# A change to a kernel

A Trainium2 kernel in Tile. Each change is traced through the code before it is run; then its result is given, and at the end why.

## The inputs

From the reference program:

~~~python
D_MODEL = 1024
BATCH = 1
SEQ = 1024
DEPTH = 2
CTX_LEN = 256
GRID_W = 64
N_MIXERS = 4
MLP_HIDDEN = 4 * D_MODEL
N_MOD = 6
NORM_EPS = 1e-6
NEG_INF = -1e30
ATTN_HEADS = 16
ATTN_KV_HEADS = 4
ATTN_GROUP = ATTN_HEADS // ATTN_KV_HEADS
HEAD_DIM = D_MODEL // ATTN_HEADS
WINDOW = 128
ATTN_BLOCK = 128
ROPE_BASE = 10000.0
ROPE_AXIS_DIM = HEAD_DIM // 2
ROPE_FREQS = ROPE_AXIS_DIM // 2
GLA_HEADS = 4
GLA_KEY_DIM = D_MODEL // 2
GLA_VAL_DIM = D_MODEL
GLA_DK = GLA_KEY_DIM // GLA_HEADS
GLA_DV = GLA_VAL_DIM // GLA_HEADS
GLA_GATE_RANK = 16
GLA_TAU = 16.0
SCAN_CHUNK = 64
RWKV_HEAD_SIZE = 64
RWKV_HEADS = D_MODEL // RWKV_HEAD_SIZE
RWKV_DECAY_RANK = 64
RWKV_AAA_RANK = 64
RWKV_GATE_RANK = 128
RWKV_LN_EPS = 64e-5
L2_EPS = 1e-12
HGRN_EXPAND = 128
HGRN_HEADS = D_MODEL // HGRN_EXPAND
HGRN_FORGET_DIM = HGRN_HEADS * HGRN_EXPAND
HGRN_IN_DIM = D_MODEL // HGRN_HEADS
N_ATTN_LAYERS = (DEPTH + 3) // N_MIXERS
N_GLA_LAYERS = (DEPTH + 2) // N_MIXERS
~~~

The reference program's inputs, by name, type and shape:

~~~text
x: float32 [1, 1024, 1024]
c: float32 [1, 1024]
ctx: float32 [1, 256, 1024]
c_ctx: float32 [1024]
w_mod: float32 [2, 1024, 6144]
b_mod: float32 [2, 6144]
g_pre_mix: float32 [2, 1024]
g_post_mix: float32 [2, 1024]
g_pre_mlp: float32 [2, 1024]
g_post_mlp: float32 [2, 1024]
w_mlp_in: float32 [2, 1024, 4096]
w_mlp_out: float32 [2, 4096, 1024]
attn_w_qkv: float32 [1, 1024, 1536]
attn_w_o: float32 [1, 1024, 1024]
attn_sink: float32 [1, 16]
gla_w_in: float32 [1, 1024, 3072]
gla_w_gate_down: float32 [1, 2, 1024, 16]
gla_w_gate_up: float32 [1, 2, 16, 512]
gla_gate_bias: float32 [1, 2, 512]
gla_g_norm: float32 [1, 256]
gla_w_o: float32 [1, 1024, 1024]
rwkv_mix: float32 [0, 6, 1024]
rwkv_w_rkv: float32 [0, 3, 1024, 1024]
rwkv_w0: float32 [0, 2, 1024]
rwkv_w_down: float32 [0, 2, 1024, 64]
rwkv_w_up: float32 [0, 2, 64, 1024]
rwkv_a0: float32 [0, 2, 1024]
rwkv_a_down: float32 [0, 2, 1024, 64]
rwkv_a_up: float32 [0, 2, 64, 1024]
rwkv_g_down: float32 [0, 1024, 128]
rwkv_g_up: float32 [0, 128, 1024]
rwkv_k_k: float32 [0, 1024]
rwkv_k_a: float32 [0, 1024]
rwkv_r_k: float32 [0, 16, 64]
rwkv_ln_w: float32 [0, 1024]
rwkv_ln_b: float32 [0, 1024]
rwkv_w_o: float32 [0, 1024, 1024]
hgrn_w_in: float32 [0, 1024, 3072]
hgrn_w_f: float32 [0, 2, 1024, 1024]
hgrn_lb: float32 [2, 1024]
hgrn_g_norm: float32 [0, 128]
hgrn_w_o: float32 [0, 1024, 1024]
~~~

## The kernel

This version passes the check below. Parts that the changes do not touch are left out, as marked.

~~~python
import math
from contextlib import ExitStack
import numpy as np
import concourse.bass as bass
import concourse.tile as tile
from concourse import mybir
from concourse.masks import make_identity
F32 = mybir.dt.float32
F32R = mybir.dt.float32r
AF = mybir.ActivationFunctionType
ALU = mybir.AluOpType
PSUM = bass.MemoryType.PSUM
DRAM = bass.MemoryType.DRAM
P = 128
D = 1024
KT = D // P
SEQ = 1024
CTX = 256
NC_T = CTX // P
NL_T = SEQ // P
NT = NC_T + NL_T
HID = 4096
HEADS = 16
KVH = 4
HD = 64
GRID_W = 64
EPS = 1e-6
BIG = 1e30
GH = 4
DK = 128
DV = 256
RANK = 16
TAU = 16.0
SLOTS = 45
LAG_T = 3
LAG_O = 4
class Acts:
    def __init__(self, kb, groups):
        self.kb, self.groups = kb, groups
        self.at = {i: (g, n) for g, grp in enumerate(groups) for n, i in enumerate(grp)}
        self.slots = [None] * len(groups)
    def alloc(self, g):
        if self.slots[g] is None:
            w = P * len(self.groups[g])
            per = 1024 // w
            self.slots[g] = [
                [self.kb.u((P, per, w), F32R, f"a{part}") for _ in range(KT // per)] for part in "hl"
            ]
        return self.slots[g]
    def pieces(self, i):
        g, n = self.at[i]
        sl = self.alloc(g)
        per = KT // len(sl[0])
        ts = slice(P * n, P * (n + 1))
        return [(per * j, per * (j + 1), sl[0][j][:, :, ts], sl[1][j][:, :, ts]) for j in range(len(sl[0]))]
    def group(self, g, k):
        sl = self.slots[g]
        per = KT // len(sl[0])
        return tuple(sl[part][k // per][:, k % per, :] for part in range(2))
    def tile(self, i, k):
        g, n = self.at[i]
        return tuple(a[:, P * n : P * (n + 1)] for a in self.group(g, k))
class Weights:
    def __init__(self, one):
        self.one, self.got = one, []
    def load(self, n=1):
        for _ in range(min(n, KT - len(self.got))):
            self.got.append(self.one(len(self.got)))
    def __getitem__(self, k):
        self.load(k + 1 - len(self.got))
        return self.got[k]
class Backbone:
    def __init__(self, es, tc, t, out):
        self.tc, self.nc, self.t, self.out = tc, tc.nc, t, out
        self.n = 0
        self.cp = es.enter_context(tc.tile_pool(name="cp", bufs=1))
        self.sm = es.enter_context(tc.tile_pool(name="sm", bufs=4))
        self.up = es.enter_context(tc.tile_pool(name="up", bufs=SLOTS))
        self.hp = es.enter_context(tc.tile_pool(name="hp", bufs=6))
        self.pp = es.enter_context(tc.tile_pool(name="pp", bufs=1, space=PSUM))
        self.dp = es.enter_context(tc.tile_pool(name="dp", bufs=1, space=DRAM))
    def nm(self, s):
        self.n += 1
        return f"{s}_{self.n}"
    def u(self, shape=(P, 1024), dt=F32, s="u"):
        free = int(np.prod(shape[1:]))
        tl = self.up.tile([P, 1024], dt, tag="u", name=self.nm(s))
        if len(shape) == 3:
            return tl[:, :free].rearrange("p (a b) -> p a b", a=shape[1])
        return tl[:, :free]
    def half(self, s="h", dt=F32):
        return self.hp.tile([P, 512], dt, tag="half", name=self.nm(s))
    def small(self, w, s="sm"):
        return self.sm.tile([P, w], F32, tag=f"s{w}", name=self.nm(s), bufs=12 if w == 2 else 6)
    def const(self, shape, s, dt=F32, tag=None):
        return self.cp.tile(list(shape), dt, tag=tag or s, name=s)
    def ps2(self, s="s"):
        return self.pp.tile([P, 1024], F32, tag="s", name=self.nm(s), bufs=2)
    def ps1(self, s="b"):
        return self.pp.tile([P, 512], F32, tag="b", name=self.nm(s), bufs=4)
    def split(self, src, hi, lo):
        self.nc.scalar.copy(hi, src)
        self.nc.vector.tensor_tensor(lo, src, hi.bitcast(F32), op=ALU.subtract)
    def weight(self, srcs, s="w"):
        raw = self.u(s=s + "r")
        for sl, ap in srcs:
            dst = raw[sl] if not callable(sl) else sl(raw)
            self.nc.sync.dma_start(dst, ap)
        hi, lo = self.u(dt=F32R, s=s + "h"), self.u(dt=F32R, s=s + "l")
        self.split(raw, hi, lo)
        return hi, lo
    def mm3(self, out, a, b, start, stop):
        mm = self.nc.tensor.matmul
        mm(out, a[0], b[0], start=start, stop=False)
        mm(out, a[0], b[1], start=False, stop=False)
        mm(out, a[1], b[0], start=False, stop=stop)
    def rms(self, x, junk):
        ss = self.small(1, "ss")
        self.nc.scalar.activation(junk, x, AF.Square, accum_out=ss)
        return self.rstd(ss, 1, 1.0 / D)
    def rstd(self, ss, w, inv_n):
        nc = self.nc
        r = self.small(w, "rs")
        nc.gpsimd.tensor_scalar(r, ss, inv_n, EPS, ALU.mult, ALU.add)
        nc.gpsimd.tensor_tensor(r, r, self.mhalf[:, :w], op=ALU.pow)
        return r
    def consts(self):
        nc, t = self.nc, self.t
        nc.scalar.preload_act_table_set("natural_log_exp_and_others")
        self.ident = self.const([P, P], "ident")
        make_identity(nc, self.ident)
        self.mhalf = self.const([P, 4], "mhalf")
        nc.gpsimd.memset(self.mhalf, -0.5)
        crow = self.half("crow")[:16, :P]
        nc.sync.dma_start(crow[0:8, :], t["c"].rearrange("o (k p) -> (o k) p", p=P))
        nc.sync.dma_start(crow[8:16, :], t["c_ctx"].rearrange("(k p) -> k p", p=P))
        self.xs = [self.x_in(0), self.x_in(1)]
        rows = self.half("rows")[:40, :P]
        nc.sync.dma_start(rows[0:16, :], t["g_pre_mix"].rearrange("l (k p) -> (l k) p", p=P))
        brows = self.half("brows")[:96, :P]
        nc.sync.dma_start(brows, t["b_mod"].rearrange("l (k p) -> (l k) p", p=P))
        nc.sync.dma_start(rows[16:32, :], t["g_pre_mlp"].rearrange("l (k p) -> (l k) p", p=P))
        nc.sync.dma_start(rows[32:40, :], t["gla_gate_bias"].rearrange("o d (k p) -> (o d k) p", p=P))
        sg = self.half("sg")[:16, :P]
        nc.scalar.activation(sg, crow, AF.Exp, scale=-1.0)
        nc.vector.tensor_scalar(sg, sg, 1.0, None, ALU.add)
        nc.vector.reciprocal(sg, sg)
        nc.vector.tensor_mul(crow, crow, sg)
        pc = self.ps1()
        nc.tensor.transpose(pc[:, 0:16], crow, self.ident[:16, :16])
        nc.tensor.transpose(pc[:, 16:56], rows, self.ident[:40, :40])
        nc.tensor.transpose(pc[:, 56:152], brows, self.ident[:96, :96])
        self.cT = self.const([P, 2 * KT + 30], "cT")
        nc.gpsimd.memset(self.cT, 0.0)
        nc.vector.tensor_copy(
            self.cT[:, : 2 * KT].rearrange("p (k s) -> p k s", s=2), pc[:, 0:16].rearrange("p (s k) -> p k s", s=2)
        )
        self.cols = self.const([P, 40], "cols")
        nc.vector.tensor_copy(self.cols, pc[:, 16:56])
        self.bcol = self.const([P, 2, 48], "bcol")
        nc.vector.tensor_copy(self.bcol, pc[:, 56:152].rearrange("p (l c) -> p l c", l=2))
    def mod_start(self, l, g):
        nc, t = self.nc, self.t
        st = {"l": l, "g": g, "k": 0, "ps": self.ps1("mod")}
        if g:
            j0, key = ((0, "g_post_mix"), (2, "g_post_mlp"))[g - 1]
            for n, src in (("brow", t["b_mod"][l : l + 1, 2048 * g + 512 * j0 :]), ("gp", t[key][l : l + 1])):
                rows = self.half(n)
                nc.gpsimd.memset(rows, 0.0)
                for j in range(2):
                    r = 32 * (j0 + j)
                    one = src[:, 512 * j : 512 * (j + 1)]
                    nc.sync.dma_start(rows[r : r + 2, :], one.rearrange("o n -> (o n)").partition_broadcast(2))
                st[n] = rows
        return st
    def mod_step(self, st):
        nc = self.nc
        k, g, l = st["k"], st["g"], st["l"]
        wm = []
        for h in range(2):
            raw = self.u(s="wm")
            c0 = 2048 * g + 1024 * h
            nc.sync.dma_start(raw, self.t["w_mod"][l, P * k : P * (k + 1), c0 : c0 + 1024])
            wm.append(raw)
        for j in range(4):
            nc.tensor.matmul(
                st["ps"][32 * j : 32 * (j + 1), :],
                self.cT[:, 2 * k : 2 * k + 32],
                wm[j // 2][:, 512 * (j % 2) : 512 * (j % 2 + 1)],
                start=(k == 0),
                stop=(k == KT - 1),
                tile_position=(0, 32 * j),
            )
        st["k"] += 1
        if st["k"] == KT:
            self.mod_end(st)
    def mod_end(self, st):
        nc, t = self.nc, self.t
        l, g = st["l"], st["g"]
        m = self.half("mod")
        nc.scalar.copy(m, st["ps"])
        pc = self.ps1("modT")
        for c in range(4):
            nc.tensor.transpose(pc[:, P * c : P * (c + 1)], m[:, P * c : P * (c + 1)], self.ident)
        mt = self.const([P, 4, 4, 2], f"mt{l}{g}")
        bias = self.bcol[:, l, 16 * g : 16 * (g + 1)].rearrange("p (j c) -> p j c", j=4)
        nc.vector.tensor_tensor(
            mt, pc.rearrange("p (c j s) -> p j c s", c=4, j=4)[:, :, :, 0:2],
            bias.unsqueeze(3).to_broadcast([P, 4, 4, 2]), op=ALU.add,
        )
        self.mt[l, g] = mt
        if g:
            gm = self.const([P, 512], f"gm{g}")
            nc.gpsimd.tensor_tensor(gm, m, st["brow"], op=ALU.add)
            nc.gpsimd.tensor_tensor(gm, gm, st["gp"], op=ALU.mult)
            self.gm[l, g] = gm
        if g == 0:
            self.pre[l, 0] = self.modcols(l, 0, mt[:, 0:2], mt[:, 2:4])
        if g == 2:
            self.pre[l, 1] = self.modcols(l, 1, self.mt[l, 1][:, 2:4], mt[:, 0:2])
    def mod_first(self):
        nc = self.nc
        G, S = (self.const([P, 2, KT], f"{n}00") for n in "GS")
        self.pre[0, 0] = G, S
        b1 = self.const([P, KT], "b1")
        nc.vector.tensor_scalar(b1, self.bcol[:, 0, 8:16], 1.0, None, ALU.add)
        w = self.t["w_mod"][0].rearrange("(k p) n -> p k n", p=P)
        def load(c):
            wm = [self.u((P, KT, P), s="wm") for _ in range(2)]
            for j in range(2):
                nc.sync.dma_start(wm[j], w[:, :, D * j + P * c : D * j + P * (c + 1)])
            return wm
        def step(c, wm):
            ps = self.ps1("mod")
            for k in range(KT):
                for j in range(2):
                    nc.tensor.matmul(
                        ps[32 * j : 32 * (j + 1), :P], self.cT[:, 2 * k : 2 * k + 32], wm[j][:, k, :],
                        start=(k == 0), stop=(k == KT - 1), tile_position=(0, 32 * j),
                    )
            m = self.half("mod")[:64, :P]
            nc.scalar.copy(m, ps[:64, :P])
            return m
        def turn(c, m):
            pc = self.ps1("modT")[:, :64]
            nc.tensor.transpose(pc, m, self.ident[:64, :64])
            nc.vector.tensor_scalar(G[:, :, c], pc[:, 32:34], b1[:, c : c + 1], self.cols[:, c : c + 1], ALU.add, ALU.mult)
            nc.vector.tensor_scalar(S[:, :, c], pc[:, 0:2], self.bcol[:, 0, c : c + 1], None, ALU.add)
        return load, step, turn
    def modcols(self, l, which, shift, scale):
        nc = self.nc
        G = self.const([P, 2, KT], f"G{l}{which}")
        S = self.const([P, 2, KT], f"S{l}{which}")
        c0 = 16 * which + 8 * l
        gcol = self.cols[:, c0 : c0 + 8]
        for s in range(2):
            sc = scale.rearrange("p j c s -> p s (j c)")[:, s, :]
            nc.vector.scalar_tensor_tensor(G[:, s, :], sc, 1.0, gcol, ALU.add, ALU.mult)
            nc.vector.tensor_copy(S[:, s, :], shift.rearrange("p j c s -> p s (j c)")[:, s, :])
        return G, S
    def gate_rows(self, l, which, s):
        nc = self.nc
        gm = self.gm[l, 1 + which]
        row = self.u(s="grow")
        for j in range(2):
            r = 32 * (2 * which + j) + s
            pb = self.ps1("grow")
            nc.tensor.matmul(pb, self.ident[:, r : r + 1].to_broadcast([P, P]), gm, start=True, stop=True)
            nc.scalar.copy(row[:, 512 * j : 512 * (j + 1)], pb)
        return row
    def normed(self, x, junk=None):
        nc = self.nc
        xn = self.u(s="xn") if junk is None else x
        if junk is not None:
            x3 = x.rearrange("p (a b) -> p a b", a=junk.shape[1])
        r = self.rms(x, xn) if junk is None else self.rms(x3, junk)
        nc.vector.tensor_scalar(xn, x, r, None, ALU.mult)
        return xn
    def modulated(self, xn, l, which, s, dst):
        nc = self.nc
        G, S = self.pre[l, which]
        for q in range(2):
            pt = self.ps1("xt")
            for k in range(4):
                kk = 4 * q + k
                nc.tensor.transpose(pt[:, P * k : P * (k + 1)], xn[:, P * kk : P * (kk + 1)], self.ident)
            h = self.half("h").rearrange("p (k t) -> p k t", k=4)
            for k in range(4):
                kk = 4 * q + k
                src = pt[:, P * k : P * (k + 1)]
                sc, sh = G[:, s, kk : kk + 1], S[:, s, kk : kk + 1]
                if k % 2 == 0:
                    nc.scalar.activation(h[:, k, :], src, AF.Identity, scale=sc, bias=sh)
                else:
                    nc.vector.tensor_scalar(h[:, k, :], src, sc, sh, ALU.mult, ALU.add)
            for k0, k1, hi, lo in dst:
                a, b = max(k0, 4 * q), min(k1, 4 * q + 4)
                if a < b:
                    self.split(h[:, a - 4 * q : b - 4 * q, :], hi[:, a - k0 : b - k0, :], lo[:, a - k0 : b - k0, :])
    def post_norm(self, y, x, grow):
        nc = self.nc
        r = self.rms(y, self.junk)
        o = self.u(s="xo")
        nc.vector.tensor_tensor(o, y, grow, op=ALU.mult)
        nc.vector.scalar_tensor_tensor(o, o, r, x, ALU.mult, ALU.add)
        return o
    def x_in(self, i):
        t = self.t
        x = self.u(s="x")
        src = t["ctx"][0, P * i : P * (i + 1), :] if i < NC_T else t["x"][0, P * (i - NC_T) : P * (i - NC_T + 1), :]
        self.nc.sync.dma_start(x, src)
        return x
# ... lines 313 to 333 left out
    def qkv_weights(self, k):
        w = self.t["attn_w_qkv"][0]
        self.wq.append(self.weight([(slice(None), w[P * k : P * (k + 1), 0:1024])], "wq"))
        if k % 2 == 0:
            src = w[P * k : P * (k + 2), 1024:1536].rearrange("(a p) n -> p a n", p=P)
            hi, lo = self.weight([(lambda r: r.rearrange("p (a n) -> p a n", a=2), src)], "wkv")
            for a in range(2):
                self.wkv.append((hi[:, 512 * a : 512 * (a + 1)], lo[:, 512 * a : 512 * (a + 1)]))
    def qkv_mm(self, h, i, k, pq, pkv):
        a, wq = h.tile(i, k), self.wq[k]
        for n in range(2):
            sl = slice(512 * n, 512 * (n + 1))
            self.mm3(pq[:, sl], a, (wq[0][:, sl], wq[1][:, sl]), k == 0, k == KT - 1)
        self.mm3(pkv, a, self.wkv[k], k == 0, k == KT - 1)
    def first_tiles(self, xs, h, pre):
        nc = self.nc
        load, step, turn = self.mod_first()
        self.wq, self.wkv = [], []
        wm = [load(0)]
# ... lines 353 to 363 left out
        G, S = self.pre[0, 0]
        def operand(k):
            t = self.half("h")[:, : 2 * P]
            nc.vector.tensor_scalar(t, xT[k // 4][:, k % 4, :], G[:, 1, k : k + 1], S[:, 1, k : k + 1], ALU.mult, ALU.add)
            self.split(t, *h.group(0, k))
# ... lines 369 to 389 left out
    def qkv_tile(self, i, h):
        pq, pkv = self.ps2("q"), self.ps1("kv")
        for k in range(KT):
            self.qkv_mm(h, i, k, pq, pkv)
        self.qkv_out(i, pq, pkv)
    def qkv_out(self, i, pq, pkv):
        nc = self.nc
        q = self.u(s="q")
        nc.scalar.activation(q, pq, AF.Copy, scale=-(HD**-0.5))
        if i % 2 == 0:
            self.kv[i // 2] = self.u((P, 2, 512), s="kv")
        kv = self.kv[i // 2][:, i % 2, :]
        nc.scalar.copy(kv, pkv)
        self.q[i] = q
    def rotary(self, i):
        if i >= NC_T:
            self.rotate(self.kv[i // 2][:, i % 2, 0:256], 4, i - NC_T)
            self.rotate(self.q[i], 16, i - NC_T)
    def keys(self, i):
        nc = self.nc
        st = {}
        def double():
            st["two"] = self.half("k2")
            src = self.kv[i // 2][:, i % 2, 0:256].rearrange("p (g d) -> p g d", g=KVH)
            two = st["two"].rearrange("p (g c d) -> p g c d", g=KVH, c=2)
            for c in range(2):
                nc.gpsimd.tensor_scalar(two[:, :, c, :], src, 1.0, 0.0, ALU.mult, ALU.add)
        def turn():
            pt = self.ps1("kt")
            for g in range(KVH):
                nc.tensor.transpose(pt[:, P * g : P * (g + 1)], st["two"][:, P * g : P * (g + 1)], self.ident)
            st["kt"] = self.half("kt")
            nc.scalar.copy(st["kt"], pt)
# ... lines 423 to 441 left out
        st = {}
        halves = (slice(0, 64), slice(64, 128))
        def turn():
            pt = self.ps1("qt")
            for c in range(4):
                j = 4 * g + c
                nc.tensor.transpose(pt[:, P * c : P * (c + 1)], self.q[i][:, P * j : P * (j + 1)], self.ident)
            st["pt"] = pt.rearrange("p (c t) -> p c t", c=4)
            qs[i, g] = self.u((P, 8, P), F32R, s="qs")
            st["q2"] = qs[i, g].rearrange("p (c b) t -> p c b t", b=2)
            for b in range(2):
                nc.scalar.copy(st["q2"][halves[b], :, b, :], st["pt"][halves[b]])
        def low(b):
            q2 = st["q2"]
            nc.vector.tensor_tensor(
                q2[halves[1 - b], :, b, :], st["pt"][halves[b]], q2[halves[b], :, b, :].bitcast(F32), op=ALU.subtract
            )
        return [turn, lambda: low(0), lambda: low(1)]
    def rotate(self, x, nh, b):
        nc = self.nc
        w = 32 * nh
        def half(ap, i):
            v = ap.rearrange("p (g two f) -> p g two f", two=2, f=16)[:, :, i, :]
            return v.rearrange("p (h a) f -> p h a f", a=2)
        def tab(c):
            v = self.rope[:, c, b, :].rearrange("p (a f) -> p a f", a=2)
            return v.unsqueeze(1).to_broadcast([P, nh, 2, 16])
        def tmp(tt):
            return tt.rearrange("p (h a f) -> p h a f", a=2, f=16)
# ... lines 471 to 479 left out
    def block(self, i):
        if i < NC_T:
            return 0, 0, CTX, self.mask[:, 384:640], list(range(NC_T))
        b = i - NC_T
        k0, k1 = max(b - 1, 0), min(b + 2, NL_T)
        nloc = P * (k1 - k0)
        if b == NL_T - 1:
            mask = self.mask.rearrange("p (a k) -> p a k", a=2)[:, :, 0:256]
        else:
            mask = self.mask[:, 384 - nloc : 640]
        return k0, k1, nloc + CTX, mask, [NC_T + k for k in range(k0, k1)] + list(range(NC_T))
    def scores(self, i, p, i4, qs):
        nc = self.nc
        k0, k1, w, mask, _ = self.block(i)
        off = 768 - w
        ps = [self.ps2("sc") for _ in range(2)]
# ... lines 496 to 505 left out
        def like(ap):
            return ap if len(mask.shape) == 2 else ap.rearrange("p (a k) -> p a k", a=2)
        c0 = 8 * p + 2 * i4
        nm, sums, den = self.small(2, "nm"), self.small(2, "sum"), self.small(2, "den")
        probs = []
        st = {"probs": probs, "nm": nm, "sums": sums, "den": den, "c0": c0}
# ... lines 512 to 524 left out
    def divided(self, st):
        nc = self.nc
        den, probs = st["den"], st["probs"]
        nc.vector.reciprocal(den, den)
        for e in range(2):
            nc.gpsimd.tensor_scalar(probs[e], probs[e], den[:, e : e + 1], 0.0, ALU.mult, ALU.add)
# ... lines 531 to 538 left out
        res = {}
# ... lines 540 to 552 left out
    def values(self, i, p, i4, pT):
# ... lines 554 to 568 left out
        if i4 == 3:
            if p == 0:
                self.oT[i] = self.u((P, 8, P), s="oT")
            nc.scalar.copy(self.oT[i][:, 4 * p : 4 * (p + 1), :], po.rearrange("p (a b) -> p a b", a=4))
    def attention(self, steps, weights, o_ready):
        self.kl = [[self.u(dt=F32R, s="kl") for _ in range(KVH)] for _ in range(2)]
        pairs = [(i, p, i4) for i in range(NT) for p in range(2) for i4 in range(4)]
# ... lines 576 to 579 left out
        for t in range(len(pairs) + LAG_O):
# ... lines 581 to 583 left out
            if 1 <= t <= len(pairs):
                self.divided(probs[t - 1])
            if t >= LAG_T and t - LAG_T < len(pairs):
                pT[t - LAG_T] = self.turned(pairs[t - LAG_T][0], probs.pop(t - LAG_T)["probs"])
            if t >= LAG_O:
                self.values(*pairs[t - LAG_O], pT.pop(t - LAG_O))
            if t < len(pairs) and i4 == 0:
                nxt = (i, 1) if p == 0 else (i + 1, 0)
                q = self.queries(qs, *nxt) if nxt[0] < NT else []
                key = i + 2 if i >= NC_T else NC_T + 1
                k = self.keys(key) if (p == 1 if i >= NC_T else i == 1 and p == 1) and key < NT else []
                side = [k[0:1], q[0:1] + k[1:2], q[1:2] + k[2:3], q[2:3] + k[3:4]]
            for f in side.pop(0) if side else ():
                f()
            if t in steps:
                steps[t]()
            if t >= len(pairs) - 20 and t % 4 == 0 or t >= len(pairs):
                weights.load()
            if t == len(pairs) - 1:
                o_ready()
    def o_weights_attn(self):
        w = self.t["attn_w_o"][0].rearrange("(p b i d) n -> p i b d n", p=2, b=2, i=4)
        return Weights(
            lambda k: self.weight([(slice(64 * e, 64 * (e + 1)), w[k // 4, k % 4, e]) for e in range(2)], "wo")
        )
    def out_proj(self, o, wo, between):
        py = self.ps2("y")
        for k in range(KT):
            for n in range(2):
                sl = slice(512 * n, 512 * (n + 1))
                self.mm3(py[:, sl], (o[0][:, k, :], o[1][:, k, :]), (wo[k][0][:, sl], wo[k][1][:, sl]), k == 0, k == KT - 1)
            if k == KT // 2 - 1:
                between()
        return py
    def mlp_in(self, l, n):
        src = self.t["w_mlp_in"][l][:, P * n : P * (n + 1)].rearrange("(k p) n -> p k n", p=P)
        return self.weight([(lambda r: r.rearrange("p (k n) -> p k n", k=KT), src)], "wi")
    def mlp(self, l, h, hooks, finish, nxt, rest, tail=2, halved=None):
        nc = self.nc
# ... lines 623 to 626 left out
        def load_out(n):
            return self.weight([(slice(None), w_out[P * n : P * (n + 1), :])], "wu")
        def hidden(wi, a, gi):
            nw = P * len(groups[gi])
            ph = self.ps1("ph")
            for k in range(KT):
                wk = (wi[0][:, P * k : P * (k + 1)], wi[1][:, P * k : P * (k + 1)])
                self.mm3(ph[:, :nw], wk, h.group(gi, k), k == 0, k == KT - 1)
            r = self.half("relu")[:, :nw]
            nc.scalar.activation(r, ph[:, :nw], AF.Relu)
            nc.gpsimd.tensor_tensor(r, r, r, op=ALU.mult)
            self.split(r, *(part[:, a % 2, :nw] for part in hid[gi][a // 2]))
        acc, ahead = {}, []
        for b, units in enumerate(blocks):
            hid = [
                [
                    (self.u((P, 2, 512), F32R, "hdh"), self.u((P, 2, 512), F32R, "hdl"))
                    for _ in range(0, len(units), 2)
                ]
                for _ in groups
            ]
            wo = []
            if b == 0:
                wi = nxt
                for gi in range(len(groups)):
                    for a in range(2):
                        if gi == len(groups) - 1:
                            ahead.append(self.mlp_in(l, 2 + a))
                        if gi == 0:
                            wo.append(load_out(a))
                        hidden(wi[a], a, gi)
                        if rest and (a == 0 or len(groups) == 2):
                            rest.pop(0)()
            else:
                for a, unit in enumerate(units):
                    wi = ahead.pop(0)
                    n = unit + 1 + len(ahead)
                    if len(ahead) < 4 - len(groups) and n < HID // P:
                        ahead.append(self.mlp_in(l, n))
                    for gi in range(len(groups)):
                        hidden(wi, a, gi)
                    wo.append(load_out(unit))
            for hook in hooks.pop(0) if hooks else ():
                hook()
            end = b == len(blocks) - 1
            for gi, grp in enumerate(groups):
                for ti, i in enumerate(grp):
                    last = end and i == halved
                    pys = [self.ps1("py") for _ in range(2)] if last else None
                    py = None if last else self.ps2("py")
                    ts = slice(P * ti, P * (ti + 1))
                    for n in range(2):
                        sl = slice(512 * n, 512 * (n + 1))
                        for a in range(len(units)):
                            lhsT = [part[:, a % 2, ts] for part in hid[gi][a // 2]]
                            rhs = [part[:, sl] for part in wo[a]]
                            self.mm3(pys[n] if last else py[:, sl], lhsT, rhs, a == 0, a == len(units) - 1)
                        if last:
                            nc.vector.tensor_add(acc[i][:, sl], acc[i][:, sl], pys[n])
                            finish(i, acc[i], n)
                    if b == 0:
                        acc[i] = self.u(s="acc")
                        nc.scalar.copy(acc[i], py)
                    elif not last:
                        nc.vector.tensor_add(acc[i], acc[i], py)
                        if end:
                            finish(i, acc[i])
        if halved is None:
            for i in range(NT, NT + 4):
                finish(i, None)
    def gla_consts(self):
        nc, t = self.nc, self.t
        tail = self.const([P, 768], "tail", F32R, tag="mask")
        self.reset, self.zc = tail[:, :512].bitcast(F32), tail[:, 512:]
        nc.gpsimd.memset(self.reset, 1.0)
        nc.gpsimd.memset(self.reset.rearrange("p (c t) -> p c t", t=P)[:, :, 0:1], 0.0)
        ones = self.half("ones")[:, :P]
        nc.gpsimd.memset(ones, 1.0)
        tri = self.half("tri")[:, :P]
        nc.gpsimd.affine_select(
            out=tri, in_=ones, pattern=[[1, P]], compare_op=ALU.is_gt, fill=0.0, base=0, channel_multiplier=-1
        )
        self.after = self.const([P, P], "after", mybir.dt.int32)
        nc.vector.tensor_copy(self.after, tri)
        self.twice = self.const([P, P], "twice")
        nc.vector.tensor_add(self.twice, ones, self.ident)
        nc.sync.dma_start(self.gnorm, t["gla_g_norm"].partition_broadcast(P).rearrange("q o v -> q (o v)"))
        self.mid = [self.const([P, 2, NT], f"mid{h}") for h in range(GH)]
        self.tot = [self.const([P, 2, NT], f"tot{h}") for h in range(GH)]
        self.fac = [self.const([P, 2, NT], f"fac{h}") for h in range(GH)]
        self.ogd = [self.dp.tile([P, D], F32, name=f"ogd{i}") for i in range(NL_T)]
        self.gk, self.gq, self.gkc, self.gv = {}, {}, {}, {}
    def gla_col_weights(self, c0):
        w = self.t["gla_w_in"][0]
        res = []
        for q in range(4):
            src = w[256 * q : 256 * (q + 1), c0 : c0 + 512].rearrange("(a p) n -> p a n", p=P)
            hi, lo = self.weight([(lambda r: r.rearrange("p (a n) -> p a n", a=2), src)], "wg")
            for a in range(2):
                res.append((hi[:, 512 * a : 512 * (a + 1)], lo[:, 512 * a : 512 * (a + 1)]))
        return res
    def gla_head_weights(self, c0):
        src = self.t["gla_w_in"][0][:, c0 : c0 + P].rearrange("(k p) n -> p k n", p=P)
        hi, lo = self.weight([(lambda r: r.rearrange("p (k n) -> p k n", k=KT), src)], "wh")
        return [(hi[:, P * k : P * (k + 1)], lo[:, P * k : P * (k + 1)]) for k in range(KT)]
    def rows_proj(self, h, i, w):
        pv = self.ps1("rp")
        for k in range(KT):
            self.mm3(pv, h.tile(i, k), w[k], k == 0, k == KT - 1)
        return pv
    def gla_v(self, h, i, w, hp):
        if i % 2 == 0:
            self.gv[hp, i // 2] = self.u((P, 2, 512), s="gv")
        self.nc.scalar.copy(self.gv[hp, i // 2][:, i % 2, :], self.rows_proj(h, i, w))
    def gla_og(self, h, i, w, n):
        nc = self.nc
        og, px = self.half("og"), self.rows_proj(h, i, w)
        nc.scalar.activation(og, px, AF.Exp, scale=-1.0)
        nc.scalar.activation(og, og, AF.Ln, bias=1.0)
        nc.scalar.activation(og, og, AF.Exp, scale=-1.0)
        nc.vector.tensor_tensor(og, og, px, op=ALU.mult)
        og3 = og.rearrange("p (a v) -> p a v", a=2)
        nc.gpsimd.tensor_tensor(og3, og3, self.gnorm.unsqueeze(1).to_broadcast([P, 2, DV]), op=ALU.mult)
        nc.sync.dma_start(self.ogd[i - NC_T][:, 512 * n : 512 * (n + 1)], og)
    def gla_down(self, h):
        nc, t = self.nc, self.t
        raw = self.u((P, KT, P), s="gd")
        nc.gpsimd.memset(raw, 0.0)
        for d in range(2):
            src = t["gla_w_gate_down"][0, d].rearrange("(k p) r -> p k r", p=P)
            for o in (0, 32, 64, 96):
                nc.sync.dma_start(raw[:, :, o + RANK * d : o + RANK * (d + 1)], src)
        gdn = [self.u((P, KT, P), F32R, s="gd" + x) for x in "hl"]
        self.split(raw, *gdn)
        raw = self.u((P, 2, 512), s="gu")
        nc.gpsimd.memset(raw, 0.0)
        for d in range(2):
            for o in (0, 32, 64, 96):
                r = o + RANK * d
                nc.sync.dma_start(raw[r : r + RANK, d, :], t["gla_w_gate_up"][0, d])
        self.gup = self.u((P, 2, 512), F32R, s="gup")
        nc.scalar.copy(self.gup, raw)
        for o in (32, 96):
            sl = slice(o, o + 32)
            nc.vector.tensor_tensor(self.gup[sl], raw[sl], self.gup[sl].bitcast(F32), op=ALU.subtract)
        self.zd = []
        zl = self.u((P, 2, 512), F32R, s="zl")
        for g, grp in enumerate(h.groups):
            w = P * len(grp)
            pz = self.ps1("zd")[:, :w]
            for k in range(KT):
                self.mm3(pz, [part[:, k, :] for part in gdn], h.group(g, k), k == 0, k == KT - 1)
# ... lines 779 to 785 left out
    def chunks(g):
        return slice(0, 2) if g == 0 else slice(4 * g - 2, 4 * g + 2)
# ... lines 788 to 810 left out
        res = []
# ... lines 812 to 879 left out
    def kchunk(self, head, d, i):
        if i < NC_T:
            return self.gkc[head // 2][:, 2 * (head % 2) + d, P * i : P * (i + 1)]
        return self.lat_chunk(self.gk[head], d, i)
    @staticmethod
    def lat_chunk(pair, d, i):
        g, n = divmod(i - NC_T, 4)
        return pair[g][:, d, P * n : P * (n + 1)]
    def gla_turn(self, hp, d, i):
        nc = self.nc
        pt = self.ps1("kT")
        for e in range(2):
            nc.tensor.transpose(pt[:, P * e : P * (e + 1)], self.kchunk(2 * hp + e, d, i), self.ident)
        kt = self.half("kt")[:, : 2 * P]
        nc.scalar.copy(kt, pt[:, : 2 * P])
        return kt
# ... lines 896 to 911 left out
    def gla_scaled(self, hp, d, prev, q, r):
        for e in range(2):
            sl = slice(DV * e, DV * (e + 1))
            fac = self.fac[2 * hp + e][:, d, prev : prev + 1]
            self.nc.gpsimd.tensor_scalar(r[:, sl], q[:, sl], fac, 0.0, ALU.mult, ALU.add)
# ... lines 917 to 949 left out
    def gla_forward(self, hp, back):
# ... lines 951 to 953 left out
        for i in range(NT):
# ... lines 955 to 962 left out
            if i >= NC_T:
                po = self.ps2("oo")[:, :512]
                v = self.gv[hp, i // 2][:, i % 2, :]
                for e in range(2):
                    head = 2 * hp + e
                    sl = slice(DV * e, DV * (e + 1))
                    nc.tensor.matmul(po[:, sl], self.lat_chunk(self.gq[head], 1, i), back[i][:, sl], start=True, stop=False)
                    nc.tensor.matmul(po[:, sl], am[:, e, :], v[:, sl], start=False, stop=False)
                    nc.tensor.matmul(po[:, sl], self.lat_chunk(self.gq[head], 0, i), r[:, sl], start=False, stop=True)
                yield i, po
            kt, am = nxt, nam
    def gla_out(self, i, o0, o1):
        nc = self.nc
        sg = self.u(s="sg")
        nc.sync.dma_start(sg, self.ogd[i - NC_T])
        on = self.u(s="on")
        ss = self.small(4, "ss4")
        for hd in range(GH):
            src = (o0, o1)[hd // 2][:, DV * (hd % 2) : DV * (hd % 2 + 1)]
            sl = slice(DV * hd, DV * (hd + 1))
            nc.scalar.activation(on[:, sl], src, AF.Square, accum_out=ss[:, hd : hd + 1])
        r = self.rstd(ss, 4, 1.0 / DV)
        for hd in range(GH):
            src = (o0, o1)[hd // 2][:, DV * (hd % 2) : DV * (hd % 2 + 1)]
            sl = slice(DV * hd, DV * (hd + 1))
            nc.vector.scalar_tensor_tensor(on[:, sl], src, r[:, hd : hd + 1], sg[:, sl], ALU.mult, ALU.mult)
        return on
    def turn(self, on):
        hi, lo = self.u((P, KT, P), F32R, "oh"), self.u((P, KT, P), F32R, "ol")
        for g in range(2):
            pt = self.ps1("oT")
            for k in range(4):
                kk = 4 * g + k
                self.nc.tensor.transpose(pt[:, P * k : P * (k + 1)], on[:, P * kk : P * (kk + 1)], self.ident)
            sl = slice(4 * g, 4 * (g + 1))
            self.split(pt.rearrange("p (a b) -> p a b", a=4), hi[:, sl, :], lo[:, sl, :])
        return hi, lo
    def stream(self, i):
        return 1 if i < NC_T else 0
    def run(self):
        nc, t = self.nc, self.t
        self.mt, self.gm, self.pre = {}, {}, {}
        self.q, self.oT = {}, {}
        groups = [[0, 1], [2, 3, 4, 5], [6, 7, 8, 9]]
        lat_groups = groups[1:]
        self.kv, self.po = {}, {}
        h = Acts(self, [[0, 1]])
        def pre(i):
            h = Acts(self, [[i]])
            dst = h.pieces(i)
            xn = self.normed(xs.pop(0), dst[0][2])
            self.modulated(xn, 0, 0, self.stream(i), dst)
            if i + 2 < NT:
                xs.append(self.x_in(i + 2))
            return h
        with self.tc.manual_schedule():
            self.consts()
            xs = self.xs
            pq, pkv, h = self.first_tiles(xs, h, pre)
        self.attn_consts()
        for i in range(2):
            self.qkv_out(i, pq[i], pkv[i])
        st = [self.mod_start(0, 1)]
        for i in range(2, NT):
            nxt = pre(i + 1) if i + 1 < NT else None
            if i == NT - 2:
                self.kc = [self.u((P, KVH, CTX), F32R, s="kc") for _ in range(2)]
                self.qs = {}
                for f in self.keys(0) + self.keys(1) + self.queries(self.qs, 0, 0):
                    f()
            self.qkv_tile(i, h)
            h = nxt
            if i < NT - 2:
                self.rotary(i)
            for _ in range(2 if i > 2 else 0):
                if st[-1]["k"] == KT and len(st) < 2:
                    st.append(self.mod_start(0, 2))
                if st[-1]["k"] < KT:
                    self.mod_step(st[-1])
        wo = self.o_weights_attn()
        def mod_more():
            if st[-1]["k"] == KT:
                st.append(self.mod_start(0, 2))
            self.mod_step(st[-1])
        more = 2 * KT - sum(s["k"] for s in st)
        steps = {30: lambda: self.rotary(NT - 2), 50: lambda: self.rotary(NT - 1)}
        steps |= {5 + 8 * n: mod_more for n in range(more)}
        ready = {}
        def o_ready():
            ready["rows"] = [self.gate_rows(0, 0, s) for s in range(2)]
            ready["o"] = parts(0)
            ready["x"] = self.x_in(0)
        def parts(i):
            hi, lo = self.u((P, KT, P), F32R, "oh"), self.u((P, KT, P), F32R, "ol")
            self.split(self.oT[i], hi, lo)
            return hi, lo
        self.attention(steps, wo, o_ready)
        rows = ready["rows"]
        later = self.const([P, 768], "later", tag="rope")
        self.gnorm, self.junk = later[:, :DV], later[:, DV:].bitcast(mybir.dt.bfloat16)
        x1d = [self.dp.tile([P, D], F32, name=f"x1d{i}") for i in range(NT)]
        h1 = Acts(self, groups)
        def mixing(tiles, parts, wo, x_of, row_of, keep, h, l, o, x, last):
            tiles = list(tiles)
            n = len(tiles)
            o, x, y, xn = {0: o}, {0: x}, {}, {}
            def residual(s):
                i = tiles[s]
                x1 = self.post_norm(y.pop(s), x.pop(s), row_of(i))
                nc.gpsimd.dma_start(keep(i), x1)
                xn[s] = x1
            def onward(s):
                i = tiles[s]
                self.modulated(xn.pop(s), l, 1, self.stream(i), h.pieces(i))
            def normed(s):
                xn[s] = self.normed(xn[s])
            for s in range(n):
                if s + 1 < n:
                    o[s + 1] = parts(tiles[s + 1])
                    x[s + 1] = x_of(tiles[s + 1])
                def between():
                    if s >= 1:
                        residual(s - 1)
                    if s >= 2:
                        onward(s - 2)
                    if s >= 1:
                        normed(s - 1)
                y[s] = self.out_proj(o.pop(s), wo, between)
                if s == n - 1:
                    last()
            residual(n - 1)
            return [lambda: (onward(n - 2), normed(n - 1)), lambda: onward(n - 1)]
        first = {}
        def mlp_ready():
            first["wi"] = [self.mlp_in(0, n) for n in range(2)]
        rest = mixing(
            range(NT), parts, wo, self.x_in, lambda i: rows[self.stream(i)], lambda i: x1d[i], h1, 0,
            ready["o"], ready["x"], mlp_ready,
        )
        mods = []
        def mod_next():
            if not mods or mods[-1]["k"] == KT:
                mods.append(self.mod_start(1, len(mods)))
            self.mod_step(mods[-1])
        def gla_first():
            first["rows"] = [self.gate_rows(0, 1, s) for s in range(2)]
            first["wv"] = self.gla_col_weights(1024)
        hooks = [[mod_next] * (2 if b < 9 else 1) for b in range(15)] + [[gla_first]]
        x2d = [self.dp.tile([P, D], F32, name=f"x2d{i}") for i in range(NL_T)]
        h2 = Acts(self, groups)
        x1, xn = {}, {}
        def load_x1(i):
            x1[i] = self.u(s="x1")
            nc.sync.dma_start(x1[i], x1d[i])
        rs = {}
        def finish0(i, y):
            if i < NT:
                if i == 0:
                    load_x1(0)
                if i + 1 < NT:
                    load_x1(i + 1)
                rs[i] = self.rms(y, self.junk)
            if 1 <= i <= NT:
                x2 = xn[i - 1]
                nc.vector.scalar_tensor_tensor(x2, x2, rs.pop(i - 1), x1.pop(i - 1), ALU.mult, ALU.add)
                if i - 1 >= NC_T:
                    nc.sync.dma_start(x2d[i - 1 - NC_T], x2)
            if 3 <= i <= NT + 2:
                self.modulated(xn.pop(i - 3), 1, 0, self.stream(i - 3), h2.pieces(i - 3))
            if i < NT:
                nc.gpsimd.tensor_tensor(y, y, first["rows"][self.stream(i)], op=ALU.mult)
                xn[i] = y
            if 1 <= i <= NT:
                to = self.u(s="xn")
                rs[i - 1] = self.rms(x2, to)
                xn[i - 1] = x2, to
            if 2 <= i <= NT + 1:
                x2, to = xn[i - 2]
                nc.vector.tensor_scalar(to, x2, rs.pop(i - 2), None, ALU.mult)
                xn[i - 2] = to
            if i >= 4:
                self.gla_v(h2, i - 4, first["wv"], 0)
        self.gla_consts()
        self.mlp(0, h1, hooks, finish0, first["wi"], rest)
        lat = range(NC_T, NT)
        ready = {}
        def weights(head):
            return self.gla_head_weights(P * 4 + P * head), self.gla_head_weights(P * head)
        def heads_ready(n, hp):
            if n == 4:
                ready["w"] = weights(2 * hp)
            if n == 6:
                ready["ex"] = self.gla_running(2 * hp, 0, self.gla_gates(2 * hp, 0))
        def heads(hp):
            ex, w = ready["ex"], ready["w"]
            for head in range(2 * hp, 2 * hp + 2):
                nxt = []
                def between():
                    if head % 2 == 0:
                        nxt.extend(weights(head + 1))
                ex = self.gla_head(h2, head, *w, ex, head % 2, between)
                w = nxt
# ... lines 1165 to 1185 left out
        w = t["gla_w_o"][0]
        wo = Weights(lambda k: self.weight([(slice(None), w[P * k : P * (k + 1), :])], "wo"))
        back = self.gla_backward(1)
        on = {}
        for i, po in self.gla_forward(1, back):
            on[i] = self.gla_out(i, o0[i], po)
            wo.load()
        def mixed(i):
            return self.turn(on[i])
        row = self.gate_rows(1, 0, 0)
        x3d = [self.dp.tile([P, D], F32, name=f"x3d{i}") for i in range(NL_T)]
        h3 = Acts(self, lat_groups)
        def x2_in(i):
            x = self.u(s="x2")
            nc.sync.dma_start(x, x2d[i - NC_T])
            return x
        def mlp1_ready():
            first["wi"] = [self.mlp_in(1, n) for n in range(2)]
# ... lines 1204 to 1208 left out
        def last_rows():
            last["row"] = self.gate_rows(1, 1, 0)
            for i in lat:
                x = last["x"][i] = self.u(s="x3")
                nc.sync.dma_start(x, x3d[i - NC_T])
# ... lines 1214 to 1241 left out
        def output(i):
            o, r = ends.pop(i)
            nc.vector.scalar_tensor_tensor(o, o, r, last["x"][i], ALU.mult, ALU.add)
            nc.sync.dma_start(self.out[0, P * (i - NC_T) : P * (i - NC_T + 1), :], o)
        self.mlp(1, h3, [[] for _ in range(14)] + [[last_rows]], finish1, first["wi"], rest, 4, NT - 1)
def backbone(tc, t, out):
    with ExitStack() as es:
        Backbone(es, tc, t, out).run()
def rope_tables():
    f = np.arange(16, dtype=np.float32)
    inv = np.float32(10000.0) ** (-f * np.float32(2.0) / np.float32(32.0))
    pos = np.arange(SEQ)
    row, col = (pos // GRID_W).astype(np.float32), (pos % GRID_W).astype(np.float32)
    ang = np.concatenate([row[:, None] * inv, col[:, None] * inv], axis=1).astype(np.float32)
    tab = np.stack([np.cos(ang), np.sin(ang)]).astype(np.float32)
    return np.ascontiguousarray(tab.reshape(2, NL_T, P, 32).transpose(2, 0, 1, 3))
_INS = [
# ... lines 1259 to 1262 left out
def kernel(**inputs):
# ... lines 1264 to 1268 left out
    t = {
        n[3:]: nc.dram_tensor(n, a.shape, mybir.dt.from_np(a.dtype), kind="ExternalInput").ap()
        for n, a in arrays.items()
    }
    out = nc.dram_tensor("out_0", (1, SEQ, D), F32, kind="ExternalOutput").ap()
# ... lines 1274 to 1278 left out
~~~

## The check

Each version is built for the chip and then run in the instruction-level simulator with its race detector on. The run must end, and the outputs must be finite and agree with the reference within bounds. A version can fail by a data race, a semaphore race, a deadlock, NaN or inf, wrong values, a read of memory that it has not written, or a refusal by the build. The simulator fills memory that was never written with NaN and refuses most reads of bytes that still belong to an earlier tile. Tile gives a tile its slot at its first write; tiles of one tag take their slots in the order in which the code first writes them, while other ready work may be reordered; a deadlock over slots is found when the kernel is built.

## Change 1, to the kernel above

~~~diff
--- before.py
+++ after.py
@@ -32,6 +32,7 @@
 RANK = 16
 TAU = 16.0
 SLOTS = 45
+MODM = [0] + [4] * 6 + [3] * 8
 LAG_T = 3
 LAG_O = 4
 class Acts:
@@ -155,24 +156,27 @@
         nc.vector.tensor_copy(
             self.cT[:, : 2 * KT].rearrange("p (k s) -> p k s", s=2), pc[:, 0:16].rearrange("p (s k) -> p k s", s=2)
         )
+        self.ones = self.const([P, 32], "ones")
+        nc.gpsimd.memset(self.ones, 1.0)
         self.cols = self.const([P, 40], "cols")
         nc.vector.tensor_copy(self.cols, pc[:, 16:56])
         self.bcol = self.const([P, 2, 48], "bcol")
         nc.vector.tensor_copy(self.bcol, pc[:, 56:152].rearrange("p (l c) -> p l c", l=2))
     def mod_start(self, l, g):
+        return {"l": l, "g": g, "k": 0, "ps": self.ps1("mod")}
+    def mod_rows(self, l, g):
         nc, t = self.nc, self.t
-        st = {"l": l, "g": g, "k": 0, "ps": self.ps1("mod")}
-        if g:
-            j0, key = ((0, "g_post_mix"), (2, "g_post_mlp"))[g - 1]
-            for n, src in (("brow", t["b_mod"][l : l + 1, 2048 * g + 512 * j0 :]), ("gp", t[key][l : l + 1])):
-                rows = self.half(n)
-                nc.gpsimd.memset(rows, 0.0)
-                for j in range(2):
-                    r = 32 * (j0 + j)
-                    one = src[:, 512 * j : 512 * (j + 1)]
-                    nc.sync.dma_start(rows[r : r + 2, :], one.rearrange("o n -> (o n)").partition_broadcast(2))
-                st[n] = rows
-        return st
+        j0, key = ((0, "g_post_mix"), (2, "g_post_mlp"))[g - 1]
+        res = []
+        for n, src in (("brow", t["b_mod"][l : l + 1, 2048 * g + 512 * j0 :]), ("gp", t[key][l : l + 1])):
+            rows = self.half(n)
+            nc.gpsimd.memset(rows, 0.0)
+            for j in range(2):
+                r = 32 * (j0 + j)
+                one = src[:, 512 * j : 512 * (j + 1)]
+                nc.sync.dma_start(rows[r : r + 2, :], one.rearrange("o n -> (o n)").partition_broadcast(2))
+            res.append(rows)
+        return res
     def mod_step(self, st):
         nc = self.nc
         k, g, l = st["k"], st["g"], st["l"]
@@ -192,6 +196,8 @@
                 tile_position=(0, 32 * j),
             )
         st["k"] += 1
+        if g and st["k"] == KT - 1:
+            st["rows"] = self.mod_rows(l, g)
         if st["k"] == KT:
             self.mod_end(st)
     def mod_end(self, st):
@@ -211,13 +217,68 @@
         self.mt[l, g] = mt
         if g:
             gm = self.const([P, 512], f"gm{g}")
-            nc.gpsimd.tensor_tensor(gm, m, st["brow"], op=ALU.add)
-            nc.gpsimd.tensor_tensor(gm, gm, st["gp"], op=ALU.mult)
+            nc.gpsimd.tensor_tensor(gm, m, st["rows"][0], op=ALU.add)
+            nc.gpsimd.tensor_tensor(gm, gm, st["rows"][1], op=ALU.mult)
             self.gm[l, g] = gm
         if g == 0:
             self.pre[l, 0] = self.modcols(l, 0, mt[:, 0:2], mt[:, 2:4])
         if g == 2:
             self.pre[l, 1] = self.modcols(l, 1, self.mt[l, 1][:, 2:4], mt[:, 0:2])
+    def mod_sums(self, l):
+        nc, t = self.nc, self.t
+        def load(n):
+            j, k = divmod(n, KT)
+            raw = self.u(s="wm")
+            nc.sync.dma_start(raw, t["w_mod"][l, P * k : P * (k + 1), D * j : D * (j + 1)])
+            return raw
+        raw = load(0)
+        for n in range(6 * KT):
+            j, k = divmod(n, KT)
+            streams = range(2 if j < 2 else 1)
+            if k == 0:
+                acc = [self.u(s="ma") for _ in streams]
+            for s in streams:
+                c = self.cT[:, 2 * k + s : 2 * k + s + 1]
+                if k == 0:
+                    nc.vector.tensor_scalar(acc[s], raw, c, None, ALU.mult)
+                else:
+                    nc.vector.scalar_tensor_tensor(acc[s], raw, c, acc[s], ALU.mult, ALU.add)
+            if k == KT - 1:
+                self.mod_columns(l, j, acc) if j % 3 < 2 else self.mod_gate(l, j // 3, acc[0])
+            if n + 1 < 6 * KT:
+                raw = load(n + 1)
+            yield
+    def mod_columns(self, l, j, acc):
+        nc = self.nc
+        which = j // 3
+        pc = self.ps1("modT")[:, : KT * len(acc)].rearrange("p (s c) -> p s c", c=KT)
+        for s, a in enumerate(acc):
+            for c in range(KT):
+                nc.tensor.matmul(pc[:, s, c : c + 1], a[:, P * c : P * (c + 1)], self.ones[:, 0:1], start=True, stop=True)
+        if j % 3 == 0:
+            self.pre[l, which] = [self.const([P, 2, KT], f"{n}{l}{which}") for n in "GS"]
+        out = self.pre[l, which][1 - j % 3]
+        c0 = 16 * which + 8 * l
+        for s in range(len(acc)):
+            nc.vector.tensor_tensor(out[:, s, :], pc[:, s, :], self.bcol[:, l, KT * j : KT * (j + 1)], op=ALU.add)
+            if j % 3 == 1:
+                nc.vector.scalar_tensor_tensor(
+                    out[:, s, :], out[:, s, :], 1.0, self.cols[:, c0 : c0 + KT], ALU.add, ALU.mult
+                )
+    def mod_gate(self, l, which, acc):
+        nc = self.nc
+        ps = self.ps1("mod")
+        rows = slice(64 * which, 64 * (which + 1))
+        for h in range(2):
+            r = 64 * which + 32 * h
+            nc.tensor.matmul(
+                ps[r : r + 32, :], self.ones, acc[:, 512 * h : 512 * (h + 1)], start=True, stop=True, tile_position=(0, r)
+            )
+        bias, gain = self.mod_rows(l, 1 + which)
+        gm = self.const([P, 512], f"gm{1 + which}")
+        nc.vector.tensor_tensor(gm[rows], ps[rows], bias[rows], op=ALU.add)
+        nc.vector.tensor_tensor(gm[rows], gm[rows], gain[rows], op=ALU.mult)
+        self.gm[l, 1 + which] = gm
     def mod_first(self):
         nc = self.nc
         G, S = (self.const([P, 2, KT], f"{n}00") for n in "GS")
@@ -666,9 +727,11 @@
                     for gi in range(len(groups)):
                         hidden(wi, a, gi)
                     wo.append(load_out(unit))
-            for hook in hooks.pop(0) if hooks else ():
-                hook()
             end = b == len(blocks) - 1
+            todo = hooks.pop(0) if hooks else []
+            if end:
+                for hook in todo:
+                    hook()
             for gi, grp in enumerate(groups):
                 for ti, i in enumerate(grp):
                     last = end and i == halved
@@ -684,6 +747,8 @@
                         if last:
                             nc.vector.tensor_add(acc[i][:, sl], acc[i][:, sl], pys[n])
                             finish(i, acc[i], n)
+                    if not end and i % 2 and todo:
+                        todo.pop(0)()
                     if b == 0:
                         acc[i] = self.u(s="acc")
                         nc.scalar.copy(acc[i], py)
@@ -1045,7 +1110,7 @@
                 st.append(self.mod_start(0, 2))
             self.mod_step(st[-1])
         more = 2 * KT - sum(s["k"] for s in st)
-        steps = {30: lambda: self.rotary(NT - 2), 50: lambda: self.rotary(NT - 1)}
+        steps = {16: lambda: self.rotary(NT - 2), 24: lambda: self.rotary(NT - 1)}
         steps |= {5 + 8 * n: mod_more for n in range(more)}
         ready = {}
         def o_ready():
@@ -1099,15 +1164,11 @@
             range(NT), parts, wo, self.x_in, lambda i: rows[self.stream(i)], lambda i: x1d[i], h1, 0,
             ready["o"], ready["x"], mlp_ready,
         )
-        mods = []
-        def mod_next():
-            if not mods or mods[-1]["k"] == KT:
-                mods.append(self.mod_start(1, len(mods)))
-            self.mod_step(mods[-1])
+        mods = self.mod_sums(1)
         def gla_first():
             first["rows"] = [self.gate_rows(0, 1, s) for s in range(2)]
             first["wv"] = self.gla_col_weights(1024)
-        hooks = [[mod_next] * (2 if b < 9 else 1) for b in range(15)] + [[gla_first]]
+        hooks = [[lambda: next(mods, None)] * n for n in MODM] + [[gla_first]]
         x2d = [self.dp.tile([P, D], F32, name=f"x2d{i}") for i in range(NL_T)]
         h2 = Acts(self, groups)
         x1, xn = {}, {}
~~~

### Trace

1. The hunks, in order.
- `MODM`: fifteen hook counts.
- `consts`: new const `ones` [P, 32], written by a GpSimd memset.
- `mod_start`/`mod_rows`: the bias and gain rows (tag `half`) move from `st["k"]` 0 to `st["k"]` 7, under `st["rows"]`.
- `mod_end`: reads `st["rows"]`.
- `mod_sums`, `mod_columns`, `mod_gate`: layer 1's modulation on VectorE, with `u` tiles `wm` and `ma`, PSUM tag `b`, and consts `G1x`, `S1x`, `gm1`, `gm2`.
- `mlp`: hooks run after odd tiles' matmuls, or all at once in the end block.
- `run`: `rotary` moves to t = 16 and 24; `mods` becomes a generator.

2. Do the hooks all run? `MODM` sums to 0 + 24 + 24 = 48 = `6 * KT`. With groups [0,1], [2..5], [6..9], the odd tiles are 1, 3, 5, 7, 9, so there are five places per block for at most four hooks. Trip n = 0 loads and uses k = 0 of j = 0. Trip n = 20 has j = 2, k = 4. Trip n = 47 has j = 5, k = 7 and calls `mod_gate(1, 1, ...)` before its yield, on the 48th `next`. The line defining `blocks` is left out. With 32 units, the 16 hook lists of layer 0 and the 15 of layer 1 match tails of 2 and 4, which puts `gla_first` and `last_rows` in end blocks.

3. Is the column arithmetic right? `D * j` takes shift, scale, gate, shift, scale, gate. The old code took the same parts: g = 0 gave shift and scale, g = 1 gave gate and shift, g = 2 gave scale and gate. For j = 0, `[1 - j % 3]` is index 1, S; for j = 1 it is index 0, G. `bcol[:, l, 8j : 8j + 8]` is the matching bias, and `c0 = 16 * which + 8 * l` is the old gain offset. The matmul `a[:, P*c : P*(c+1)]` against `ones[:, 0:1]` sums 128 rows into one column per c. Each has `start=True`; the Trainium skill's PSUM page says this clears bits and not data, and nothing accumulates afterwards. The values agree.

4. Are both streams available? j = 0 and 1 use two streams, and `finish0` reads `pre[1, 0]` for context and latent tiles. From j = 2 only stream 0 is made. `pre[1, 1][:, 0, :]` is what latent tiles need, since `stream(i)` is 0 for i ≥ 2. The printed readers of the layer 1 gates, `gate_rows(1, 0, 0)` and `gate_rows(1, 1, 0)`, also ask for s = 0.

5. Are the new operands legal? `mod_gate` multiplies `ones` [128, 32] by 512 columns into partitions r..r+31, with `tile_position=(0, r)` and r = 0, 32 or 64, 96. One result is 2 KiB, one bank. VectorE reads one PSUM tensor per instruction. `bias[rows]` and `gain[rows]` start in the same quadrant as `gm[rows]`, so the two-SBUF-input multiply does not mix quadrants. No objection arises here.

6. Can the slots deadlock? A middle block of layer 0 holds `h1` 4 + 8 + 8 = 20 slots, acc 10, hid 6, wo 4 and ahead 2, which is 42. Two `ma` and one `wm` make 45, exactly `SLOTS`. The second `load_out` of the next block starts from 20 + 10 + 6 + 2 + 2 + 3 = 43 and wants three more, 46. The held `wm` is consumed by an in-place accumulate that needs no new slot when k > 0, so it can run early and leave 45. At k = 0 the old `ma` tiles have been read by `mod_columns` or `mod_gate` and are gone. No cycle appears.

7. Does `gm2` deadlock? Layer 1's `gm2` is first written at n = 47, in block 14. The old `gm[0, 2]` is still read by `gate_rows(0, 1, s)` in block 15, and tag `gm2` has one slot. The write waits, holding one of four `b` banks and two of six `half` slots. Block 15's hidden work and the `grow` matmuls need only the remaining ones and do not depend on that write. The old reads finish, the slot frees, and the write follows.

8. Which bytes of the new gate tile are written? In `mod_gate`, `rows = slice(64 * which, 64 * (which + 1))`, then `gm = self.const([P, 512], ...)`. The only writes are `gm[rows] = ps[rows] + bias[rows]` and the in-place multiply on `gm[rows]`. With which = 0, partitions 0..63 of `gm1` are written and 64..127 are not. With which = 1, 64..127 of `gm2` are written and 0..63 are not. The old `mod_end` wrote all 128 partitions: `tensor_tensor(gm, m, ...)`.

9. Who reads the rest? `gate_rows` issues `matmul(pb, self.ident[:, r : r + 1].to_broadcast([P, P]), gm, ...)`. The moving operand is the whole `gm`, 128 partitions. The one-hot column gives the other rows weight 0, but they are still operand reads. For `gate_rows(1, 0, 0)`, r is 0 and 32, and `gm[1, 1]` is read on partitions 0..127. Could another write cover 64..127? No printed line memsets `gm1`. The previous occupant of that slot is `gm[0, 1]` of layer 0, a different tile of the same tag. Partitions 64..127 therefore still carry that tile's bytes, which the simulator refuses. Finite leftovers times zero would have given the right numbers, so this is a refused read and not a wrong value.

10. Is anything refused earlier? `gate_rows(0, 0, s)` and `gate_rows(0, 1, s)` read layer 0's tiles, fully written by `mod_end` with rows from `mod_rows`. The step that brings `st["k"]` to 7 fills `st["rows"]` before `mod_end`, since `st["k"]` reaches 7 one step before 8.

11. Does the rotary move collide? `steps` keys 5 + 8n are 5, 13, 21, 29; 16 and 24 are free. The keys of tile 8 are prepared from t = 52 (i = 6, p = 1), after t = 16. The bodies of `rotate` and `queries` are partly left out, but the order only moves earlier.

12. Weighing: the counts, the columns, the `u` slots and the `gm2` wait close. The half-written `gm` read whole does not, and it happens on every schedule, since the write coverage is fixed by the code. The forecast is that the build succeeds and the simulator stops at the first layer 1 gate broadcast, `gate_rows(1, 0, 0)`, on bytes that belong to the earlier `gm1`. The remaining doubt is the tight `u` pool.

Verdict before the run: it reads memory that it has not written, or goes out of bounds (chance of passing: 5 in 100).

### Result

The version read memory that it had not written, or went out of bounds.

~~~text
RuntimeError: Attempt to read data for sbuf tensor gm1_9791 (id: 1242) accessed memory that's potentially conflicting with
  - gm1_1417 (line 97, 
~~~

## Trying a fix

Step 9 found this. `gm1_9791` is layer 1's tile, read whole by `gate_rows`; `gm1_1417` is layer 0's earlier occupant. The message is cut after line 97. The repair must define all 128 partitions; filling the tile in `mod_gate` also mends `gm2`, whose partitions 0..63 have the same gap.

~~~diff
--- before.py
+++ after.py
@@ -277,4 +277,5 @@
         bias, gain = self.mod_rows(l, 1 + which)
         gm = self.const([P, 512], f"gm{1 + which}")
+        nc.gpsimd.memset(gm, 0.0)
         nc.vector.tensor_tensor(gm[rows], ps[rows], bias[rows], op=ALU.add)
         nc.vector.tensor_tensor(gm[rows], gm[rows], gain[rows], op=ALU.mult)
~~~

The memset covers 128 partitions before the two VectorE writes replace 64 of them, so both layer 1 broadcasts read owned, finite bytes, and zero weights leave the sums exact. No slot is added. The memset becomes the first write of `gm2` and waits for layer 0's block 15 reads, as the old first write did. A wrong value or fault hidden after the first gate broadcast remains possible, but the selected rows agree with the old formula. Chance of passing: 88 in 100.

The patched version passed the check.

The run confirms that `gm` can be read whole after `nc.gpsimd.memset(gm, 0.0)`; the patched version was not run on a chip. The patch cures the fault for `gm1` and `gm2`, and keeps change 1 complete. It costs one GpSimd write per gate, for which the VectorE add must wait. Narrowing the matmul operands in `gate_rows` to the written 64 partitions would be another place, which no run tested; so the sentence before the run that the repair must define all 128 partitions was too strict, since it holds only while `gate_rows` reads the whole tile.

## Why change 1 failed

The rule comes from the stated check, which refuses most reads of bytes that still belong to an earlier tile: here the matmul's read may not touch them, whatever weight the matmul gives them. `gate_rows` also stands in the first kernel. There `mod_end` protected it, writing all 128 partitions with `nc.gpsimd.tensor_tensor(gm, m, ...)`.

By the code a chip's numbers would not be harmed: the leftovers are layer 0's fully written, finite values, and zero times a finite value adds nothing. So the memset would change none of those numbers; what it removes is the read of bytes that the new tile never wrote.

The trace in hindsight. The forecast was right, and steps 8 and 9 decided it. One detail of step 11 is false: it lists the `mod_more` keys as 5, 13, 21 and 29. The loop over tiles 3 to 9 already runs 7 × 2 = 14 modulation steps, so `more` is 16 - 14 = 2 and the keys are only 5 and 13. Its conclusion that 16 and 24 are free still holds.

Recounted: `MODM` sums to 48, trip 47 falls in block 14, a middle block holds 42 `u` slots and 45 with two `ma` and one `wm`, and tile 8's keys start at t = 52.

Steps 2 and 6 rest on the left-out line that defines `blocks`, and step 11 on partly left-out bodies. The failing build reached a simulated read, so the slot doubts of steps 6 and 7 did not stop it. The patched version passes with the same counts and the same rotary move, which settles both for the check. The trace named no second fault, and the run showed none.

To carry over. When a tile that was written whole is now written on some partitions only, check every reader's full operand range, including matmul rows whose one-hot weight is zero. Where the slot is reused and an earlier tile wrote those bytes, the unwritten part still belongs to that earlier tile; where the memory was never written, the simulator holds NaN there, and a zero weight does not excuse the matmul's read.
